# A change to a kernel

A Trainium2 kernel in raw Bass. Each change is traced through the code before it is run; then its result is given, and at the end why.

## The inputs

From the reference program:

~~~python
D_MODEL = 1024
BATCH = 1
SEQ = 512
DEPTH = 2
CTX_LEN = 256
GRID_W = 64
MIX_W = D_MODEL
FOURIER_W = MIX_W // 4
FOURIER_GROUPS = 4
FOURIER_GD = FOURIER_W // FOURIER_GROUPS
POOL_W = MIX_W // 4
POOL_WINDOWS = (2, 4, 8, 16)
POOL_GD = POOL_W // len(POOL_WINDOWS)
ATTN_W = MIX_W - FOURIER_W - POOL_W
QK_DIM = 64
V_DIM = 2 * QK_DIM
N_HEADS = ATTN_W // V_DIM
QK_W = N_HEADS * 2 * QK_DIM
Q_BLOCK = 128
ROPE_THETA = 10000.0
EPS = 1e-6
A_OFF = 0
B_OFF = A_OFF + FOURIER_W
Q_OFF = B_OFF + POOL_W
K_OFF = Q_OFF + QK_W
V_OFF = K_OFF + QK_W
G_OFF = V_OFF + ATTN_W
IN_W = G_OFF + MIX_W
HEAD_DIM = 128
RET_HEADS = D_MODEL // (2 * HEAD_DIM)
RET_DK = HEAD_DIM
RET_DV = HEAD_DIM
HGRN_HEADS = D_MODEL // (2 * HEAD_DIM)
HGRN_DK = HEAD_DIM
HGRN_DV = HEAD_DIM
RET_WIDTH = RET_HEADS * RET_DV
HGRN_WIDTH = HGRN_HEADS * HGRN_DV
MIX_WIDTH = RET_WIDTH + HGRN_WIDTH
RET_QK_W = RET_HEADS * RET_DK
HGRN_QK_W = HGRN_HEADS * HGRN_DK
IN_COLS = sum(SPLIT_SIZES)
D_FF = 2816
def setup_inputs(seed=0):
    out = dict(first_inputs(seed))
    for name, value in second_inputs(seed + 1).items():
        if name != "x":
            out[name + "_2"] = value
    return out
def setup_inputs(seed=0):
    import zlib
    import numpy as np
    out = dict(_drawn_inputs(seed))
    spreads = {}
    factors = {'norm_g': 3.99,
     'qk_norm_g': 8.0,
     'lam_vecs': 4.487,
     'subln_g': 7.383,
     'ret_norm_w_2': 26.189,
     'hgrn_norm_w_2': 27.146,
     'hgrn_lb_logits_2': 8.0,
     'norm1_w_2': 6.784,
     'norm2_w_2': 7.677,
     'ada_b_2': 3.791,
     'conv_b_2': 47.022,
     'final_norm_w_2': 7.33}
    for name, (base, spread) in spreads.items():
        noise = np.random.default_rng([zlib.crc32(name.encode()), seed]).standard_normal(out[name].shape)
        drawn = base * np.exp(spread * noise) if base else spread * noise
        out[name] = jnp.asarray(drawn.astype(out[name].dtype))
    for name, factor in factors.items():
        out[name] = (out[name] * factor).astype(out[name].dtype)
    return out
~~~

## The kernel

This version passes the check below. Parts that the changes do not touch are left out, as marked.

~~~python
import math
from contextlib import contextmanager
import numpy as np
import concourse.bass as bass
from concourse import mybir
F32 = mybir.dt.float32
F32R = mybir.dt.float32r
I32 = mybir.dt.int32
ALU = mybir.AluOpType
ACT = mybir.ActivationFunctionType
AX = mybir.AxisListType.X
ET = mybir.EngineType
P = 128
D = 1024
KT = D // P
TX = 512
TC = 256
TA = TX + TC
EPS = 1e-6
GRID_W = 64
QK = 64
HEADS = 4
FF = 2816
FFH = FF // P // 2
CHUNK_COLS = 256
LEVELS = (1, 2, 4, 8, 16, 32, 64)
SLOT = FFH * P
def tables():
# ... lines 29 to 54 left out
    col = np.tile(np.arange(GRID_W), rows).astype(f4)
# ... lines 56 to 60 left out
    def dft(length):
        k = np.arange(length)
        a = 2 * np.pi * (np.outer(k, k) % length) / length
        c = np.stack([np.cos(a), np.sin(a)]) / math.sqrt(length)
        return c.reshape(2, length // P, P, length).transpose(2, 0, 1, 3).astype(f4)
    out["dft_x"] = dft(TX)
    out["dft_ctx"] = dft(TC)
    def inv_counts(length):
        t_ = np.arange(length)
        r = []
        for w in (2, 4, 8, 16):
            lo, hi = w // 2, w - w // 2 - 1
            a, b = np.clip(t_ - lo, 0, length - 1), np.clip(t_ + hi, 0, length - 1)
            r.append(1.0 / (b - a + 1))
        r = np.array(r)
        return np.repeat(r.reshape(2, 2, 1, length), 64, 2).reshape(2, P, length).transpose(1, 0, 2)
# ... lines 77 to 91 left out
class Engine:
    def __init__(self, nc, e, kind, name, hold=False):
        self.e, self.kind, self.sem, self.n, self.pass_ = e, kind, nc.alloc_semaphore(name), 0, None
        self.hold = nc.alloc_semaphore(name + "_holds") if hold else None
    def wait(self, *tokens):
        for sem, value in tokens:
            self.e.wait_ge(sem, value)
        if self.hold and any(not isinstance(value, int) for _, value in tokens):
            self.e.sem_inc(self.hold, 1)
        return self.e
    def now(self):
        if self.pass_ is None:
            return (self.sem, self.n)
        i, per, base = self.pass_
        return (self.sem, i * per + (base + self.n))
    def did(self, instruction):
        instruction.then_inc(self.sem, 1)
        self.n += 1
        return self.now()
@contextmanager
def passes(nc, n, counts):
    with nc.Fori(0, n, engines=[e.kind for e in counts]) as i:
        for e, per in counts.items():
            e.pass_, e.n = (i, per, e.n), 0
        yield i
        for e, per in counts.items():
            assert e.n == per, (e.kind, "marks in a pass:", e.n, "declared", per)
            e.n, e.pass_ = e.pass_[2] + n * per, None
def pipeline(n, *steps):
    for turn in range(n + len(steps) - 1):
        for s in range(len(steps) - 1, -1, -1):
            if 0 <= turn - s < n:
                steps[s](turn - s)
class Program:
    def __init__(self, nc, dram):
        self.nc, self.dram = nc, dram
        self.T = Engine(nc, nc.tensor, ET.PE, "tensor_progress")
        self.V = Engine(nc, nc.vector, ET.DVE, "vector_progress")
        self.A = Engine(nc, nc.scalar, ET.Activation, "scalar_progress", hold=True)
        self.G = Engine(nc, nc.gpsimd, ET.Pool, "gpsimd_progress")
        self.S = Engine(nc, nc.sync, ET.SP, "sync_progress", hold=True)
# ... lines 133 to 150 left out
        self.h_hi = self.place("h_hi", [P, KT, TA], F32R)
        self.h_lo = self.place("h_lo", [P, KT, TA], F32R)
# ... lines 153 to 160 left out
        self.eps = self.place("eps", [P, 1])
# ... lines 162 to 166 left out
        self.ps = nc.alloc_psum_tensor("ps", [P, 8, 512], F32)
    def place_ring(self, tag, floats):
        self.top = self.ring_base
        self.raw = [self.place(f"w_raw_{tag}{j}", [P, floats]) for j in (0, 1)]
        self.hi = [self.place(f"w_hi_{tag}{j}", [P, floats], F32R) for j in (0, 1)]
        self.lo = [self.place(f"w_lo_{tag}{j}", [P, floats], F32R) for j in (0, 1)]
    def place(self, name, shape, dt=F32, at=None):
        size = 4
        for s in shape[1:]:
            size *= s
        t = self.nc.alloc_sbuf_tensor_at(name, shape, dt, offset=self.top if at is None else at)
        if at is None:
            self.top += (size + 31) // 32 * 32
        return t
    def banks(self, b, n):
        return self.ps[:, :, :].rearrange("p b n -> p (b n)")[:, b * 512:b * 512 + n]
    def load_vectors(self):
        nc, d = self.nc, self.dram
        rows = self.place("vector_rows", [P, 5, P], at=self.lower)
        self.col, self.vectors_dma = {}, nc.alloc_semaphore("vectors_landed")
        plan = []
        r = 0
        def add(name, n, srcs):
            nonlocal r
            if r // P != (r + n - 1) // P:
                r = (r + P - 1) // P * P
            self.col[name] = r
            plan.append((r, n, srcs))
            r += n
        def rows_of(name, n):
            ap = d[name]
            letters = "abc"[:len(ap.shape)]
            flat = ap if len(ap.shape) == 1 else ap.rearrange(f"{' '.join(letters)} -> ({' '.join(letters)})")
            add(name, n, [(slice(0, P), flat.rearrange("(r p) -> r p", p=P))])
# ... lines 201 to 223 left out
    def column(self, name, k=0, n=1):
        return self.colsf[:, self.col[name] + k:self.col[name] + k + n]
# ... lines 226 to 234 left out
    def grant_slots(self, evac):
        for j in (0, 1):
            self.T.e.sem_inc(self.used[j], 1)
            self.G.e.sem_inc(self.split[j], 1)
            evac.e.sem_inc(self.freed[j], 1)
        self.uses = 0
    def round_tile(self, j, use, k):
        self.A.wait((self.landed[j], use * 16), (self.used[j], use))
        self.A.e.activation(self.hi[j][:, 0:k * P], self.raw[j][:, 0:k * P], ACT.Copy).then_inc(self.rounded[j], 1)
    def split_tile(self, j, use, k):
        self.G.wait((self.rounded[j], use))
        self.G.e.tensor_tensor(self.lo[j][:, 0:k * P], self.raw[j][:, 0:k * P], self.hi[j][:, 0:k * P].bitcast(F32),
                               ALU.subtract).then_inc(self.split[j], 1)
    def prime(self, k):
        self.round_tile(0, self.uses + 1, k)
        self.split_tile(0, self.uses + 1, k)
    def linear(self, n, k, source, moving, ready, act_evac, vec_evac=None, act_counts=0, vec_counts=0, then_k=None,
               mod=(), ready_tiles=None):
        nc, T, V, A, G = self.nc, self.T, self.V, self.A, self.G
# ... lines 254 to 269 left out
        with nc.Fori(0, half, engines=[ET.PE]) as i:
            for j in (0, 1):
                nc.tensor.wait_ge(self.split[j], i + (u + 2))
                nc.tensor.wait_ge(self.freed[j], i + (u + 1))
                for q in range(k):
                    if ready_tiles:
                        T.wait(*ready_tiles[q])
                    w_hi = self.hi[j][:, q * P:(q + 1) * P]
                    w_lo = self.lo[j][:, q * P:(q + 1) * P]
# ... lines 279 to 315 left out
    def mod_setup(self):
        self.pool_scratch = self.top
        self.mod_w = [self.place(f"mod_w{s}", [P, KT, CHUNK_COLS]) for s in (0, 1)]
        self.mod_acc = [[self.place(f"mod_acc{s}{v}", [P, CHUNK_COLS]) for v in (0, 1)] for s in (0, 1)]
        for s in (0, 1):
            self.V.e.sem_inc(self.mod_summed[s], 1)
    def mod_chunk(self, slot, source, outs):
        return {"slot": slot, "source": source, "outs": outs}
    def mod_counts(self, m):
        return (KT + 1) * len(m["outs"]) - 1
    def mod_use(self, m, i, add):
        return i + (self.mod_uses[m["slot"]] + add)
    def mod_load(self, m, i):
        s = m["slot"]
        self.S.wait((self.mod_summed[s], self.mod_use(m, i, 1)))
        self.S.e.dma_start(self.mod_w[s][:, :, :], m["source"](i)).then_inc(self.mod_landed[s], 16)
    def mod_sum(self, m, i):
        s, V = m["slot"], self.V
# ... lines 334 to 346 left out
    def mod_turn(self, m, i):
        s = m["slot"]
        self.T.wait((self.mod_summed[s], self.mod_use(m, i, 2)))
        for v in range(len(m["outs"])):
            for q in range(2):
                k = v * 2 + q
                last = self.T.e.matmul(self.ps[:, 7 - s, k:k + 1], self.mod_acc[s][v][:, q * P:(q + 1) * P],
                                       self.ones[:, 0:1], start=True, stop=True)
        last.then_inc(self.mod_turned[s], 1)
    def mod_finish(self, m, i):
        s, V = m["slot"], self.V
        V.wait((self.mod_turned[s], self.mod_use(m, i, 1)))
        for v, (_, out, bias) in enumerate(m["outs"]):
            k = v * 2
            V.did(V.e.tensor_tensor(out(i), self.ps[:, 7 - s, k:k + 2], bias(i), ALU.add))
    def mod_alone(self, n, mods):
        nc = self.nc
        with nc.Fori(0, n, engines=[ET.SP]) as i:
            for m in mods:
                self.mod_load(m, i)
        with nc.Fori(0, n, engines=[ET.PE]) as i:
            for m in mods:
                self.mod_turn(m, i)
        with passes(nc, n, {self.V: sum(self.mod_counts(m) for m in mods)}) as i:
            for m in mods:
                self.mod_sum(m, i)
            for m in mods:
                self.mod_finish(m, i)
        self.mod_last = self.V.now()
        for m in mods:
            self.mod_uses[m["slot"]] += n
    def add_squares(self, x, cut, square):
        V = self.V
        V.wait(V.did(V.e.tensor_tensor(square, x, x, ALU.mult)))
        V.wait(V.did(V.e.tensor_tensor(self.ssq[:, cut], self.ssq[:, cut], square, ALU.add)))
    def norm(self, t, ready, segments, free):
        T, V, A, G = self.T, self.V, self.A, self.G
        rstd, tmp, h = self.norm_buffers
        for e in (T, V, A):
            e.wait(*ready, *free)
        for b in range(0, t, 512):
            last = T.e.matmul(self.ps[:, 4 + b // 512, 0:min(512, t - b)], self.ones, self.ssq[:, b:min(t, b + 512)],
                              start=True, stop=True)
        A.wait(T.did(last))
        V.wait(A.did(A.e.activation(rstd[:, 0:t], self.banks(4, t), ACT.Sqrt, bias=self.eps[:, 0:1], scale=1.0 / D)))
        V.wait(V.did(V.e.reciprocal(rstd[:, 0:t], rstd[:, 0:t])))
        normed, value, hi_done, lo_done = {}, {}, {}, {}
        def scale(k):
            if k >= 3:
                V.wait(hi_done[k - 3], value[k - 3])
            normed[k] = V.did(V.e.tensor_tensor(tmp[k % 3][:, 0:t], self.xT[:, k, 0:t], rstd[:, 0:t], ALU.mult))
        def modulate(k):
            V.wait(normed[k])
            A.wait(normed[k])
            if k >= 3:
                V.wait(lo_done[k - 3])
            for first, count, gain, shift in segments:
                cut = slice(first, first + count)
                value[k] = V.did(V.e.tensor_scalar(h[k % 3][:, cut], tmp[k % 3][:, cut], gain[:, k:k + 1],
                                                   shift[:, k:k + 1], ALU.mult, ALU.add))
                hi_done[k] = A.did(A.e.activation(self.h_hi[:, k, cut], tmp[k % 3][:, cut], ACT.Identity,
                                                  bias=shift[:, k:k + 1], scale=gain[:, k:k + 1]))
        def rest(k):
            e = G if k % 3 else V
            e.wait(value[k], hi_done[k])
            lo_done[k] = e.did(e.e.tensor_tensor(self.h_lo[:, k, 0:t], h[k % 3][:, 0:t],
                                                 self.h_hi[:, k, 0:t].bitcast(F32), ALU.subtract))
        pipeline(KT, scale, modulate, rest)
        return [[hi_done[k], lo_done[k]] for k in range(KT)]
    def split_pair(self, k, cut, value, ready):
        self.A.wait(*ready)
        hh = self.A.did(self.A.e.activation(self.h_hi[:, k, cut], value, ACT.Copy))
        self.G.wait(*ready, hh)
        return self.G.did(self.G.e.tensor_tensor(self.h_lo[:, k, cut], value, self.h_hi[:, k, cut].bitcast(F32),
                                                 ALU.subtract))
X_, C_ = slice(0, TX), slice(TX, TA)
TILE_A, TILE_B, TILE_Q, TILE_K, TILE_V, TILE_G = 0, 2, 4, 8, 12, 16
def load_x(p):
    nc, T, A = p.nc, p.T, p.A
# ... lines 426 to 439 left out
def first_block(p):
    nc, T, V, A, G = p.nc, p.T, p.V, p.A, p.G
# ... lines 442 to 444 left out
    eps = V.did(nc.vector.memset(p.eps[:, :], EPS))
# ... lines 446 to 463 left out
    sub_gain = p.small[:, 8:10]
# ... lines 465 to 475 left out
    groups_in = nc.alloc_semaphore("group_weights_landed")
# ... lines 477 to 483 left out
    def mod1(l, slot, chunk):
        def source(i):
            return w_mod[l].rearrange("(k p) n -> p k n", p=P)[:, :, bass.ds(chunk(i) * CHUNK_COLS, CHUNK_COLS)]
        outs = [(8 * v, lambda i, v=v: p.mod1[:, l, v, bass.ds(chunk(i) * 2, 2)],
                 lambda i: p.colsf[:, bass.ds(chunk(i) * 2 + (p.col["b_mod"] + 24 * l), 2)]) for v in (0, 1)]
        return p.mod_chunk(slot, source, outs)
    def mod2(l, slot, chunk):
        def source(i):
            return ada[l].rearrange("(k p) n -> p k n", p=P)[:, :, bass.ds(chunk(i) * CHUNK_COLS, CHUNK_COLS)]
        return p.mod_chunk(slot, source, [
            (16, lambda i: p.mod2[:, bass.ds(chunk(i) * 2 + 48 * l, 2)],
             lambda i: p.colsf[:, bass.ds(chunk(i) * 2 + (p.col["ada_b_2"] + 48 * l), 2)])])
    V.wait(c_there)
    T.wait(V.now())
    p.mod_alone(6, [mod1(0, 0, lambda i: i * 2), mod1(0, 1, lambda i: i * 2 + 1)])
    proj = p.place("proj", [P, 24, TA])
# ... lines 500 to 511 left out
    for l in range(2):
        update_ctx = l == 0
# ... lines 514 to 522 left out
        h_tiles = p.norm(TA, [*x_ready, V.now()], segments, free)
        def w_in(first):
            return lambda i, j: p.dram["w_in"][l].rearrange("(k p) n -> p k n", p=P)[
                :, :, bass.ds(i * (2 * P) + (first + j) * P, P)]
        def to_proj(first, func, ctx):
            def evac(i, j, use):
                A.wait((p.used[j], use))
                x = A.e.activation(proj[:, bass.ds(i * 2 + (first + j), 1), X_].rearrange("p o t -> p (o t)"),
                                   p.ps[:, j, :], func)
                if ctx:
                    x = A.e.activation(proj[:, bass.ds(i * 2 + (first + j), 1), C_].rearrange("p o t -> p (o t)"),
                                       p.ps[:, 2 + j, 0:TC], func)
                x.then_inc(p.freed[j], 1)
            return evac
        both = [(0, 0, TX), (2, TX, TC)]
        only_x = [(0, 0, TX)]
        if l == 0:
            p.linear(16, KT, w_in(0), both, [], to_proj(0, ACT.Identity, True), then_k=KT, ready_tiles=h_tiles,
                     mod=[mod1(1, 0, lambda i: i), mod2(0, 1, lambda i: i)])
            p.linear(8, KT, w_in(16), both, [], to_proj(16, ACT.Silu, True),
                     mod=[mod1(1, 0, lambda i: i + 8), mod2(0, 1, lambda i: i + 8)])
        else:
            p.linear(8, KT, w_in(0), only_x, [], to_proj(0, ACT.Identity, False), then_k=KT, ready_tiles=h_tiles,
                     mod=[mod2(0, 0, lambda i: i + 12), mod2(1, 1, lambda i: i)])
            p.linear(8, KT, w_in(8), both, [], to_proj(8, ACT.Identity, True), then_k=KT,
                     mod=[mod2(0, 0, lambda i: i + 16), mod2(1, 1, lambda i: i + 4)])
            p.linear(8, KT, w_in(16), only_x, [], to_proj(16, ACT.Silu, False),
                     mod=[mod2(0, 0, lambda i: i + 20), mod2(1, 1, lambda i: i + 8)])
        projected = list(p.banks_read) + [p.mod_last, p.product_done]
        t = TA if update_ctx else TX
        load_tables(p, l, projected)
        qk_done = norm_rope(p, l, proj, qk_gain, projected, gains_ready)
        fourier(p, l, proj, wblk, t, qk_done, groups_ready)
        pool_done = pooling(p, l, proj, wblk, t, qk_done)
        p.S.wait(*pool_done)
        heads_done = attention(p, l, proj, lam, t, pool_done)
        p.prime(KT)
        mixed = mix(p, l, proj, sub_gain, t, heads_done)
        def w_out(i, j):
            return p.dram["w_out"][l].rearrange("(k p) n -> p k n", p=P)[:, :, bass.ds(i * (2 * P) + j * P, P)]
        def residual(i, j, use):
            V.wait((p.used[j], use))
            xk = p.xT[:, bass.ds(i * 2 + j, 1), X_].rearrange("p o t -> p (o t)")
            x = V.e.scalar_tensor_tensor(xk, p.ps[:, j, :], p.mod1[:, l, 0, bass.ds(i * 2 + (16 + j), 1)], xk,
                                         ALU.mult, ALU.add)
            if update_ctx:
                xk = p.xT[:, bass.ds(i * 2 + j, 1), C_].rearrange("p o t -> p (o t)")
                x = V.e.scalar_tensor_tensor(xk, p.ps[:, 2 + j, 0:TC], p.mod1[:, l, 1, bass.ds(i * 2 + (16 + j), 1)],
                                             xk, ALU.mult, ALU.add)
            x.then_inc(p.freed[j], 1)
            V.wait((p.freed[j], use))
            whole = slice(0, TA if update_ctx else TX)
            p.add_squares(flat(p.xT[:, bass.ds(i * 2 + j, 1), whole]), whole, square[:, whole])
        V.wait(*mixed)
        V.wait(V.did(V.e.memset(p.ssq[:, 0:t], 0.0)))
        mods = ([mod2(1, 1, lambda i: i + 12)] if l == 0 else
                [mod2(1, 0, lambda i: i + 16), mod2(1, 1, lambda i: i + 20)])
        p.linear(8, KT, w_out, both if update_ctx else only_x, mixed, lambda i, j, use: None, residual, vec_counts=4,
                 then_k=KT if l == 0 else None, mod=mods)
        x_ready, free = [*p.banks_read, V.now()], [*p.banks_read, p.mod_last, p.product_done, *mixed]
    return x_ready
def load_tables(p, l, ready):
    if l == 0:
        p.tables_in = p.nc.alloc_semaphore("tables_landed")
    p.dft_x = p.place(f"dft_x{l}", [P, 2, 4, TX], at=p.lower)
    p.dft_ctx = p.place(f"dft_ctx{l}", [P, 2, 2, TC], at=p.lower + 16384)
    p.inv_count = p.place(f"inv_count{l}", [P, 2, TA], at=p.lower + 20480)
    p.S.wait(*ready)
    p.S.e.dma_start(p.dft_x[:, :, :, :], p.dram["dft_x"]).then_inc(p.tables_in, 16)
    p.S.e.dma_start(p.dft_ctx[:, :, :, :], p.dram["dft_ctx"]).then_inc(p.tables_in, 16)
    p.S.e.dma_start(p.inv_count[:, :, :], p.dram["inv_count"]).then_inc(p.tables_in, 16)
    p.tables_ready = (p.tables_in, 48 * (l + 1))
    p.scratch = p.lower + 26624
def flat(ap):
    return ap.rearrange("p o t -> p (o t)")
def norm_rope(p, l, proj, qk_gain, ready, gains_ready):
    T, V, A, G, base = p.T, p.V, p.A, p.G, p.scratch
    sq = [p.place(f"qk_sq{l}{j}", [P, TA], at=base + j * 3072) for j in range(3)]
    rs = [p.place(f"qk_rs{l}{j}", [P, TA], at=base + 9216 + j * 3072) for j in range(3)]
    for e in (A, V, T, G):
        e.wait(*ready, gains_ready)
    with passes(p.nc, 2, {T: 8, V: 16, A: 8, G: 4}) as i:
        start = [e.now() for e in (T, V, A, G)]
        for e in (T, V, A, G):
            e.wait(*start)
        tile = [flat(proj[:, bass.ds(i * 4 + (TILE_Q + k), 1), :]) for k in range(4)]
        tile_x = [flat(proj[:, bass.ds(i * 4 + (TILE_Q + k), 1), X_]) for k in range(4)]
        squared, summed, rooted, normed, turned, cosine, done = ({} for _ in range(7))
        def square(k):
            if k >= 3:
                A.wait(done[k - 3])
            squared[k] = A.did(A.e.activation(sq[k % 3][:, :], tile[k], ACT.Square))
        def total(k):
            b = 3 * (k % 2)
            T.wait(squared[k])
            if k >= 2:
                T.wait(rooted[k - 2])
            T.e.matmul(p.ps[:, b, :], p.ones_half, sq[k % 3][:, 0:TX], start=True, stop=True)
            summed[k] = T.did(T.e.matmul(p.ps[:, b + 1, 0:TC], p.ones_half, sq[k % 3][:, TX:TA], start=True,
                                         stop=True))
        def root(k):
            A.wait(summed[k])
            rooted[k] = A.did(A.e.activation(rs[k % 3][:, :], p.banks(3 * (k % 2), TA), ACT.Sqrt,
                                             bias=p.eps[:, 0:1], scale=1.0 / QK))
        def norm(k):
            V.wait(rooted[k])
            V.wait(V.did(V.e.reciprocal(rs[k % 3][:, :], rs[k % 3][:, :])))
            normed[k] = V.did(V.e.scalar_tensor_tensor(tile[k], tile[k], qk_gain[:, l, bass.ds(i * 4 + k, 1)],
                                                       rs[k % 3][:, :], ALU.mult, ALU.mult))
        def turn(k):
            T.wait(normed[k])
            if k >= 2:
                T.wait(done[k - 2])
            turned[k] = T.did(T.e.matmul(p.ps[:, 3 * (k % 2) + 2, :], p.rot_axial, tile_x[k], start=True, stop=True))
            G.wait(normed[k], summed[k])
            cosine[k] = G.did(G.e.tensor_tensor(sq[k % 3][:, 0:TX], tile_x[k], p.rope[:, 0, :], ALU.mult))
        def combine(k):
            V.wait(turned[k], normed[k])
            s = V.did(V.e.tensor_tensor(rs[k % 3][:, 0:TX], p.ps[:, 3 * (k % 2) + 2, :], p.rope[:, 1, :], ALU.mult))
            V.wait(s, cosine[k])
            done[k] = V.did(V.e.tensor_tensor(tile_x[k], sq[k % 3][:, 0:TX], rs[k % 3][:, 0:TX], ALU.add))
        def total_root(k):
            total(k)
            root(k)
        def norm_turn(k):
            norm(k)
            turn(k)
        pipeline(4, square, total_root, norm_turn, combine)
    return [e.now() for e in (T, V, A, G)]
def fourier(p, l, proj, wblk, t, ready, groups_ready):
    T, A, base = p.T, p.A, p.scratch
# ... lines 654 to 658 left out
    for g in range(2):
        for s, m in enumerate((p.dft_c, p.dft_ns)):
            last = T.e.matmul(p.ps[:, 6, (2 * g + s) * P:(2 * g + s + 1) * P], m, wblk[:, l, 1, g, :],
                              start=True, stop=True)
    A.wait(T.did(last))
    folded = A.did(A.e.activation(cw[:, :, :, :].rearrange("p g s n -> p (g s n)"), p.ps[:, 6, :], ACT.Copy))
# ... lines 665 to 673 left out
    for first, length, tab in ((0, TX, p.dft_x), (TX, TC, p.dft_ctx)):
        if first >= t:
            continue
        T.wait(A.now())
        moved = []
        for g in range(2):
# ... lines 680 to 693 left out
def pooling(p, l, proj, wblk, t, ready):
    T, V, A, base = p.T, p.V, p.A, p.pool_scratch
# ... lines 696 to 725 left out
    for first, length, g in parts:
        cut = slice(first, first + length)
        T.wait(*done[first, g], A.now())
        A.wait(T.did(T.e.matmul(p.ps[:, 6 + g, 0:length], wblk[:, l, 0, g, :], mean[:, g, cut], start=True, stop=True)))
        A.did(A.e.activation(proj[:, TILE_B + g, cut], p.ps[:, 6 + g, 0:length], ACT.Copy,
                             scale=p.column("pool_scale", 2 * l + g)))
    return [V.now(), A.now(), T.now()]
def attention(p, l, proj, neg_lam, t, ready):
    T, V, A, G, base = p.T, p.V, p.A, p.G, p.lower
# ... lines 735 to 746 left out
    with passes(p.nc, HEADS, {T: 1 + 3 * n + outs, V: 2 + 7 * n, A: 2 + 3 * n + outs}) as i:
# ... lines 748 to 755 left out
        def keys(q):
            return (0, TA) if q < TX // P else (TX, TC)
# ... lines 758 to 784 left out
        def combine(q):
            count, s, b = keys(q)[1], st[:, q % 2, :], q % 2
            V.wait(exps[2 * q], exps[2 * q + 1])
            V.wait(V.did(V.e.reciprocal(s[:, 6:8], s[:, 4:6])))
            V.wait(V.did(V.e.tensor_scalar(prob[b][1][:, 0:count], prob[b][1][:, 0:count], s[:, 7:8],
                                           neg_lam[:, l:l + 1], ALU.mult, ALU.mult)))
            combined[q] = V.did(V.e.scalar_tensor_tensor(prob[b][0][:, 0:count], prob[b][0][:, 0:count], s[:, 6:7],
                                                         prob[b][1][:, 0:count], ALU.mult, ALU.add))
        def transpose(q):
            first, count = keys(q)
            b, k0 = q % 2, first // P
            T.wait(combined[q], moved[q - 1] if q else v_ready)
            for k in range(count // P):
                last = T.e.transpose(p.banks(6, count)[:, k * P:(k + 1) * P], prob[b][0][:, k * P:(k + 1) * P], p.ident)
            turned[q] = T.did(last)
            A.wait(turned[q])
            moved[q] = A.did(A.e.activation(pt[:, k0:k0 + count // P, q * P:(q + 1) * P],
                                            p.banks(6, count).rearrange("p (k n) -> p k n", n=P), ACT.Copy))
        T.wait(q_in, k_in)
        scores(0)
        T.wait(v_in)
        for k in range(TA // P):
            last = T.e.transpose(p.banks(6, TA)[:, k * P:(k + 1) * P], vt[:, k * P:(k + 1) * P], p.ident)
        A.wait(T.did(last))
        v_ready = A.did(A.e.activation(v[:, :, :].rearrange("p k n -> p (k n)"), p.banks(6, TA), ACT.Copy))
        softmax(0)
        for q in range(1, queries + 1):
# ... lines 812 to 817 left out
        for out, (first, count, k0) in enumerate(((0, TX, 0), (TX, TC, TX // P))[:outs]):
# ... lines 819 to 823 left out
            A.did(A.e.activation(flat(proj[:, bass.ds(i + TILE_Q, 1), first:first + count]),
                                 p.ps[:, 6 + out, 0:count], ACT.Copy))
    return [e.now() for e in (T, V, A)]
def mix(p, l, proj, sub_gain, t, ready):
    T, V, A, G, base = p.T, p.V, p.A, p.G, p.mix_scratch
    sq = [p.place(f"m_sq{l}{b}", [P, TA], at=base + 3072 * b) for b in range(3)]
    rs = [p.place(f"m_rs{l}{b}", [P, TA], at=base + 9216 + 3072 * b) for b in range(3)]
    for e in (T, V, A, G):
        e.wait(*ready)
    heads = [(proj[:, TILE_Q + h, 0:t], sub_gain[:, l:l + 1], proj[:, TILE_G + 4 + h, 0:t]) for h in range(HEADS)]
    plain = [(proj[:, tile, 0:t], None, proj[:, TILE_G + k, 0:t])
             for k, tile in enumerate((TILE_A, TILE_A + 1, TILE_B, TILE_B + 1))]
    return norm_gate_split(p, heads + plain, [4, 5, 6, 7, 0, 1, 2, 3], t, [s[:, 0:t] for s in sq], [r[:, 0:t] for r in rs])
def norm_gate_split(p, items, tiles, t, sq, rs):
    T, V, A, G = p.T, p.V, p.A, p.G
    squared, summed, rooted, scaled, gated, hi, lo = ({} for _ in range(7))
    def square(k):
        o, gain, _ = items[k]
        if gain is not None:
            if k >= 3:
                A.wait(summed[k - 3])
            squared[k] = A.did(A.e.activation(sq[k % 3], o, ACT.Square))
    def total(k):
        if k in squared:
            b = 2 * (k % 3)
            T.wait(squared[k])
            if k >= 3:
                T.wait(rooted[k - 3])
            for c in range(0, t, 512):
                w = min(512, t - c)
                last = T.e.matmul(p.ps[:, b + c // 512, 0:w], p.ones, sq[k % 3][:, c:c + w], start=True, stop=True)
            summed[k] = T.did(last)
    def root(k):
        if k in squared:
            A.wait(summed[k])
            if k >= 3:
                A.wait(scaled[k - 3])
            rooted[k] = A.did(A.e.activation(rs[k % 3], p.banks(2 * (k % 3), t), ACT.Sqrt, bias=p.eps[:, 0:1],
                                             scale=1.0 / P))
    def scale(k):
        o, gain, _ = items[k]
        if k in squared:
            V.wait(rooted[k])
            V.wait(V.did(V.e.reciprocal(rs[k % 3], rs[k % 3])))
            scaled[k] = V.did(V.e.scalar_tensor_tensor(o, o, gain, rs[k % 3], ALU.mult, ALU.mult))
    def gate(k):
        o, _, g = items[k]
        if k in scaled:
            V.wait(scaled[k])
        gated[k] = V.did(V.e.tensor_tensor(o, o, g, ALU.mult))
    def high(k):
        A.wait(gated[k])
        hi[k] = A.did(A.e.activation(p.h_hi[:, tiles[k], 0:t], items[k][0], ACT.Copy))
    def low(k):
        G.wait(gated[k], hi[k])
        lo[k] = G.did(G.e.tensor_tensor(p.h_lo[:, tiles[k], 0:t], items[k][0], p.h_hi[:, tiles[k], 0:t].bitcast(F32),
                                        ALU.subtract))
    pipeline(len(items), square, total, root, scale, gate, high, low)
    return [V.now(), A.now(), G.now()]
RQ, RK, RV, RG, HQ, HF, HI, HG = range(0, 32, 4)
SH1, SC1, G1, SH2, SC2, G2 = range(0, 48, 8)
def second_block(p):
    nc, T, V, A, G, S = p.nc, p.T, p.V, p.A, p.G, p.S
    p.place_ring("second", SLOT)
    rope = p.place("rope_half", [P, 2, TX])
    decay = p.place("decay", [P, HEADS, TX])
    masks = p.place("level_masks", [P, 8, P], I32)
    vec = p.place("layer_vectors", [P, 176])
    bounds = p.place("lower_bounds", [P, 2, HEADS])
    proj = p.place("proj_second", [P, 32, TX])
    room = p.top - 32 * TX * 4
# ... lines 895 to 901 left out
    conv_linear = nc.alloc_semaphore("conv_linear")
    conv_silu = nc.alloc_semaphore("conv_silu")
    tables_in = nc.alloc_semaphore("second_tables_landed")
# ... lines 905 to 909 left out
    for l in range(2):
        V.wait(t)
        V.did(V.e.tensor_tensor(e[:, 4 * l:4 * l + 4], lg[:, 4 * l:4 * l + 4], mx, ALU.subtract))
    A.wait(V.now())
    t = A.did(A.e.activation(e, e, ACT.Exp))
    V.wait(t)
    t = V.did(V.e.tensor_tensor(tot, e[:, 0:4], e[:, 4:8], ALU.add))
# ... lines 917 to 919 left out
    for l in range(2):
        V.did(V.e.tensor_tensor(e[:, 4 * l:4 * l + 4], e[:, 4 * l:4 * l + 4], tot, ALU.mult))
    V.wait(V.now())
    t = V.did(V.e.tensor_tensor(mx, e[:, 0:4], e[:, 4:8], ALU.add))
    V.did(V.e.tensor_tensor(bounds[:, 0, :], e[:, 0:4], e[:, 0:4], ALU.subtract))
    V.wait(t)
    V.did(V.e.tensor_tensor(bounds[:, 1, :], mx, e[:, 0:4], ALU.subtract))
    for en in (V, A, T, G, S):
        en.wait(V.now(), (tables_in, 48))
    layer_sems = [x.sem for x in (T, V, A, G)] + [A.hold, S.hold, conv_linear, conv_silu,
                  *p.landed, *p.rounded, *p.split, *p.used, *p.freed]
    def new_layer():
        nc.all_engine_barrier()
        for s in layer_sems:
            G.e.sem_clear(s)
        nc.all_engine_barrier()
    new_layer()
    with nc.Fori(0, 2) as l:
# ... lines 938 to 941 left out
        fields, at = {}, 0
        def take(name, src, n):
            nonlocal at
            fields[name] = vec[:, at:at + n]
            V.did(V.e.tensor_copy(vec[:, at:at + n], src))
            at += n
# ... lines 948 to 955 left out
        take("lb", bounds[:, bass.ds(l, 1), :].rearrange("p o h -> p (o h)"), 4)
        V.wait(V.now())
        gains = p.small[:, 32:48]
        keep = p.small[:, 48:52]
        mod = fields["mod"]
        V.did(V.e.scalar_tensor_tensor(gains[:, 0:8], mod[:, SC1:SC1 + 8], 1.0, fields["norm1"], ALU.add, ALU.mult))
        V.did(V.e.scalar_tensor_tensor(gains[:, 8:16], mod[:, SC2:SC2 + 8], 1.0, fields["norm2"], ALU.add, ALU.mult))
        vectors = V.did(V.e.tensor_scalar(keep, fields["lb"], -1.0, 1.0, ALU.mult, ALU.add))
        def columns_of(name, first):
            def source(i, j):
                return p.dram[name].rearrange("l (k p) n -> p l k n", p=P)[
                    :, bass.ds(l, 1), :, bass.ds(i * (2 * P) + (first + j) * P, P)].rearrange("p o k n -> p (o k) n")
            return source
        p.prime(KT)
        V.wait(vectors); A.wait(vectors)
        h_tiles = p.norm(TX, [vectors], [(0, TX, gains[:, 0:8], mod[:, SH1:SH1 + 8])], [])
        only_x = [(0, 0, TX)]
        def to_proj(first, func):
            def evac(i, j, use):
                A.wait((p.used[j], use))
                A.e.activation(flat(proj[:, bass.ds(i * 2 + (first + j), 1), :]), p.ps[:, j, :],
                               func).then_inc(p.freed[j], 1)
            return evac
        for first, n, func in ((0, 12, ACT.Identity), (12, 8, ACT.Silu), (20, 8, ACT.Identity), (28, 4, ACT.Silu)):
            p.linear(n, KT, columns_of("w_in_2", first), only_x, [],
                     to_proj(first, func), then_k=KT, ready_tiles=h_tiles if first == 0 else None)
        projected = [*p.banks_read, p.product_done]
        retention_done = retention(p, proj, rope, decay, projected)
        hgrn_done = hgrn(p, proj, masks, fields["lb"], keep, retention_done)
        mixed = mix_heads(p, proj, fields, hgrn_done)
        def residual(gate, squares):
            def evac(i, j, use):
                V.wait((p.used[j], use))
                xk = flat(p.xT[:, bass.ds(i * 2 + j, 1), X_])
                V.e.scalar_tensor_tensor(xk, p.ps[:, j, :], vec[:, bass.ds(i * 2 + (gate + j), 1)], xk,
                                         ALU.mult, ALU.add).then_inc(p.freed[j], 1)
                V.wait((p.freed[j], use))
                if squares:
                    p.add_squares(xk, X_, square[:, :])
            return evac
        V.wait(*mixed)
        V.wait(V.did(V.e.memset(p.ssq[:, X_], 0.0)))
        p.linear(8, KT, columns_of("w_out_2", 0), only_x, mixed, lambda i, j, use: None, residual(G1, True),
                 vec_counts=4, then_k=KT)
        h_tiles = p.norm(TX, [*p.banks_read, V.now()], [(0, TX, gains[:, 8:16], mod[:, SH2:SH2 + 8])],
                         [*p.banks_read, p.product_done, *mixed])
        for half in range(2):
            u, done0 = p.uses, half * FFH
            act_free = [p.product_done]
            def gate_val(i, j, half=half):
                name = ("w_gate_2", "w_val_2")[j]
                return p.dram[name].rearrange("l (k p) n -> p l k n", p=P)[
                    :, bass.ds(l, 1), :, bass.ds(i * P + half * FFH * P, P)].rearrange("p o k n -> p (o k) n")
            def conv_col(i, k, half=half):
                at_ = k * 22 + half * FFH
                base = 48 + 8 + 8 + 4 + 4 + 22
                return vec[:, bass.ds(i + (base + at_), 1)]
            def bias_col(i, half=half):
                return vec[:, bass.ds(i + (48 + 8 + 8 + 4 + 4 + half * FFH), 1)]
            def act_side(i, j, use, u=u):
                if j == 0:
                    A.wait((p.used[0], use), (p.freed[1], use - 1))
                    A.e.activation(conv[:, :], p.ps[:, 0, :], ACT.Identity, bias=bias_col(i),
                                   scale=conv_col(i, 2)).then_inc(conv_linear, 1)
                else:
                    A.wait((p.freed[0], use))
                    A.e.activation(conv[:, :], conv[:, :], ACT.Silu).then_inc(conv_silu, 1)
            def vec_side(i, j, use, done0=done0):
                if j == 0:
                    V.wait((conv_linear, i + (done0 + 1)))
# ... lines 1026 to 1028 left out
                    V.e.scalar_tensor_tensor(conv[:, 2:TX], p.ps[:, 0, 0:TX - 2], conv_col(i, 0), conv[:, 2:TX],
                                             ALU.mult, ALU.add).then_inc(p.freed[0], 1)
                else:
                    V.wait((conv_silu, i + (done0 + 1)), (p.used[1], use))
                    V.e.tensor_tensor(actf[:, :], conv[:, :], p.ps[:, 1, :], ALU.mult).then_inc(p.freed[1], 1)
                    V.wait((p.freed[1], use))
                    hi_t, lo_t = (flat(x[:, bass.ds(i, 1), :]) for x in (act_hi, act_lo))
                    t = V.did(V.e.tensor_copy(hi_t, actf[:, :]))
# ... lines 1037 to 1042 left out
            def down(i, j, half=half):
                return p.dram["w_down_2"].rearrange("l (k p) n -> p l k n", p=P)[
                    :, bass.ds(l, 1), half * FFH:(half + 1) * FFH, bass.ds(i * (2 * P) + j * P, P)].rearrange(
                    "p o k n -> p (o k) n")
# ... lines 1047 to 1060 left out
def retention(p, proj, rope, decay, ready):
    T, V, A, G, base = p.T, p.V, p.A, p.G, p.lower
    q = [p.place(f"r_{n}", [P, TX], at=base + 2048 * k) for k, n in enumerate(("q", "k"))]
    t2 = [p.place(f"r_t{k}", [P, TX], at=base + 4096 + 2048 * k) for k in range(2)]
    vt = p.place("r_vt", [P, TX], at=base + 8192)
    v = p.place("r_v", [P, 4, P], at=base + 10240)
    st = p.place("r_st", [P, 4, TX], at=base + 12288)
    for e in (T, V, A, G):
        e.wait(*ready)
    with passes(p.nc, HEADS, {T: 8, V: 10, A: 2, G: 1}) as i:
        start = [T.now(), V.now(), A.now(), G.now()]
        for e in (T, V, A, G):
            e.wait(*start)
        v_in = G.did(G.e.tensor_copy(vt[:, :], flat(proj[:, bass.ds(i + RV, 1), :])))
        rotated = []
        for k, tile in enumerate((RQ, RK)):
            x = flat(proj[:, bass.ds(i + tile, 1), :])
            turned = T.did(T.e.matmul(p.ps[:, 5 + k, :], p.rot_half, x, start=True, stop=True))
            a = V.did(V.e.tensor_tensor(q[k][:, :], x, rope[:, 0, :], ALU.mult))
            V.wait(turned)
            b = V.did(V.e.tensor_tensor(t2[k][:, :], p.ps[:, 5 + k, :], rope[:, 1, :], ALU.mult))
            V.wait(a, b)
            rotated.append(V.did(V.e.tensor_tensor(q[k][:, :], q[k][:, :], t2[k][:, :], ALU.add)))
        T.wait(v_in)
        for k in range(4):
            last = T.e.transpose(p.ps[:, 7, k * P:(k + 1) * P], vt[:, k * P:(k + 1) * P], p.ident)
        A.wait(T.did(last))
        v_ready = A.did(A.e.activation(v[:, :, :].rearrange("p k n -> p (k n)"), p.ps[:, 7, :], ACT.Copy))
        T.wait(*rotated)
        decayed = []
        for j in range(4):
            w = TX - j * P
            s = T.did(T.e.matmul(p.ps[:, j, 0:w], q[1][:, j * P:(j + 1) * P], q[0][:, j * P:TX], start=True, stop=True))
            V.wait(s)
            decayed.append(V.did(V.e.tensor_tensor(st[:, j, 0:w], p.ps[:, j, 0:w],
                                                   decay[:, bass.ds(i, 1), 0:w].rearrange("p o t -> p (o t)"),
                                                   ALU.mult)))
        T.wait(v_ready)
        for j in range(4):
            T.wait(decayed[j])
            last = T.e.matmul(p.ps[:, 4, j * P:TX], v[:, j, :], st[:, j, 0:TX - j * P], start=(j == 0), stop=(j == 3))
        A.wait(T.did(last))
        A.did(A.e.activation(flat(proj[:, bass.ds(i + RQ, 1), :]), p.ps[:, 4, :], ACT.Copy))
    return [T.now(), V.now(), A.now(), G.now()]
def hgrn(p, proj, masks, lb, keep, ready):
    T, V, A, G, base = p.T, p.V, p.A, p.G, p.lower
    N = HEADS * TX
# ... lines 1108 to 1138 left out
    for level in range(len(LEVELS) + 1):
# ... lines 1140 to 1167 left out
        scored[level] = T.did(last)
        V.wait(scored[level], zero, *([taken[level - 1]] if level else []))
        taken[level] = V.did(V.e.copy_predicated(
            diag[:, :].rearrange("p (c n) -> p c n", n=P),
# ... lines 1172 to 1198 left out
    for h in range(HEADS):
        for c in range(2):
            at = 4 * h * P
            last = T.e.matmul(p.ps[:, 4 + h, c * 256:(c + 1) * 256], kl[:, at + c * P:at + (c + 1) * P],
                              ql[:, at + 2 * P:at + 4 * P], start=True, stop=True)
    A.wait(T.did(last), scored[7])
    far_in = A.did(A.e.activation(far, p.banks(4, N), ACT.Copy))
    T.wait(near_in, far_in, taken[7])
    sources = lambda h, tq: (
        [(k, far[:, h * TX + k * 256 + (tq - 2) * P:][:, 0:P]) for k in (0, 1)] if tq >= 2 else []) + (
        [(tq - 1, near[:, (2 * h + tq // 2) * P:][:, 0:P])] if tq % 2 else []) + [
        (tq, diag[:, (4 * h + tq) * P:][:, 0:P])]
    for h in range(HEADS):
        for tq in range(4):
            terms = sources(h, tq)
            for n, (k, s) in enumerate(terms):
                last = T.e.matmul(p.ps[:, h, tq * P:(tq + 1) * P], v[:, h, k, :], s, start=(n == 0),
                                  stop=(n == len(terms) - 1))
        A.wait(T.did(last))
        A.did(A.e.activation(proj[:, HQ + h, :], p.ps[:, h, :], ACT.Copy))
    return [T.now(), V.now(), A.now(), G.now()]
def mix_heads(p, proj, fields, ready):
    T, V, A, G = p.T, p.V, p.A, p.G
    for e in (T, V, A, G):
        e.wait(*ready)
    items = [(proj[:, RQ + h, :], fields["head_gain_r"][:, h:h + 1], proj[:, RG + h, :]) for h in range(HEADS)] + \
            [(proj[:, HQ + h, :], fields["head_gain_h"][:, h:h + 1], proj[:, HG + h, :]) for h in range(HEADS)]
    return norm_gate_split(p, items, range(8), TX, [proj[:, RK + b, :] for b in range(3)],
                           [proj[:, RK + 3 + b, :] for b in range(3)])
def final_norm(p, proj):
    T, V, A, S = p.T, p.V, p.A, p.S
    rs = proj[:, 2, :]
    y = [proj[:, 3 + b, :] for b in (0, 1)]
    rows = proj[:, 8:16, :].rearrange("p a t -> p (a t)").rearrange("p (t d) -> p t d", d=D)
    A.wait(T.did(T.e.matmul(p.ps[:, 0, :], p.ones, p.ssq[:, X_], start=True, stop=True)))
    V.wait(A.did(A.e.activation(rs, p.ps[:, 0, :], ACT.Sqrt, bias=p.eps[:, 0:1], scale=1.0 / D)))
    V.wait(V.did(V.e.reciprocal(rs, rs)))
    turned, copied = [], []
    for k in range(KT):
        b = k % 2
        if k >= 2:
            V.wait(turned[k - 2])
            T.wait(copied[k - 2])
        T.wait(V.did(V.e.scalar_tensor_tensor(y[b], p.xT[:, k, X_], p.column("final_norm_w_2", k), rs,
                                              ALU.mult, ALU.mult)))
        for t in range(4):
            last = T.e.transpose(p.ps[:, 2 + b, t * P:(t + 1) * P], y[b][:, t * P:(t + 1) * P], p.ident)
        turned.append(T.did(last))
        A.wait(turned[-1])
        copied.append(A.did(A.e.activation(rows[:, :, k * P:(k + 1) * P],
                                           p.ps[:, 2 + b, :].rearrange("p (t n) -> p t n", n=P), ACT.Copy)))
    S.wait(A.now())
    S.e.dma_start(p.dram["out"].rearrange("b (t p) d -> p (b t) d", p=P), rows).then_inc(p.out_stored, 16)
    S.wait((p.out_stored, 16))
def kernel(**inputs):
    import concourse.bacc as bacc
    from concourse.bass_utils import run_bass_kernel_spmd as run
    nc = bacc.Bacc("TRN2", target_bir_lowering=False, num_devices=1)
    arrays = {k: np.ascontiguousarray(v) for k, v in inputs.items()}
    arrays.update(tables())
    dram = {k: nc.dram_tensor(f"in_{k}", v.shape, mybir.dt.from_np(v.dtype), kind="ExternalInput").ap()
            for k, v in arrays.items()}
    dram["out"] = nc.dram_tensor("out", (1, TX, D), F32, kind="ExternalOutput").ap()
    p = Program(nc, dram)
# ... lines 1263 to 1265 left out
    second_block(p)
    r = run(nc, [{f"in_{k}": v for k, v in arrays.items()}], core_ids=[0])
    return r.results[0]["out"]
~~~

## The check

Each version is built for the chip and then run in the instruction-level simulator with its race detector on. The run must end, and the outputs must be finite and agree with the reference within bounds. A version can fail by a data race, a semaphore race, a deadlock, NaN or inf, wrong values, a read of memory that it has not written, or a refusal by the build. The simulator fills memory that was never written with NaN and refuses most reads of bytes that still belong to an earlier tile.

## Change 1, to the kernel above

~~~diff
--- before.py
+++ after.py
@@ -379,6 +379,10 @@
         V = self.V
         V.wait(V.did(V.e.tensor_tensor(square, x, x, ALU.mult)))
         V.wait(V.did(V.e.tensor_tensor(self.ssq[:, cut], self.ssq[:, cut], square, ALU.add)))
+    def logarithm(self, out, total, n):
+        return self.A.did(self.A.e.activation(out, total, ACT.Ln, bias=self.eps[:, 0:1], scale=1.0 / n))
+    def inverse_root(self, x):
+        return self.A.did(self.A.e.activation(x, x, ACT.Exp, scale=-0.5))
     def norm(self, t, ready, segments, free):
         T, V, A, G = self.T, self.V, self.A, self.G
         rstd, tmp, h = self.norm_buffers
@@ -388,8 +392,8 @@
             last = T.e.matmul(self.ps[:, 4 + b // 512, 0:min(512, t - b)], self.ones, self.ssq[:, b:min(t, b + 512)],
                               start=True, stop=True)
         A.wait(T.did(last))
-        V.wait(A.did(A.e.activation(rstd[:, 0:t], self.banks(4, t), ACT.Sqrt, bias=self.eps[:, 0:1], scale=1.0 / D)))
-        V.wait(V.did(V.e.reciprocal(rstd[:, 0:t], rstd[:, 0:t])))
+        A.wait(self.logarithm(rstd[:, 0:t], self.banks(4, t), D))
+        V.wait(self.inverse_root(rstd[:, 0:t]))
         normed, value, hi_done, lo_done = {}, {}, {}, {}
         def scale(k):
             if k >= 3:
@@ -557,7 +561,7 @@
         p.S.wait(*pool_done)
         heads_done = attention(p, l, proj, lam, t, pool_done)
         p.prime(KT)
-        mixed = mix(p, l, proj, sub_gain, t, heads_done)
+        h_tiles, mixed = mix(p, l, proj, sub_gain, t, heads_done)
         def w_out(i, j):
             return p.dram["w_out"][l].rearrange("(k p) n -> p k n", p=P)[:, :, bass.ds(i * (2 * P) + j * P, P)]
         def residual(i, j, use):
@@ -577,7 +581,8 @@
         V.wait(V.did(V.e.memset(p.ssq[:, 0:t], 0.0)))
         mods = ([mod2(1, 1, lambda i: i + 12)] if l == 0 else
                 [mod2(1, 0, lambda i: i + 16), mod2(1, 1, lambda i: i + 20)])
-        p.linear(8, KT, w_out, both if update_ctx else only_x, mixed, lambda i, j, use: None, residual, vec_counts=4,
+        p.linear(8, KT, w_out, both if update_ctx else only_x, [], lambda i, j, use: None, residual, vec_counts=4,
+                 ready_tiles=h_tiles,
                  then_k=KT if l == 0 else None, mod=mods)
         x_ready, free = [*p.banks_read, V.now()], [*p.banks_read, p.mod_last, p.product_done, *mixed]
     return x_ready
@@ -601,7 +606,7 @@
     rs = [p.place(f"qk_rs{l}{j}", [P, TA], at=base + 9216 + j * 3072) for j in range(3)]
     for e in (A, V, T, G):
         e.wait(*ready, gains_ready)
-    with passes(p.nc, 2, {T: 8, V: 16, A: 8, G: 4}) as i:
+    with passes(p.nc, 2, {T: 8, V: 12, A: 12, G: 4}) as i:
         start = [e.now() for e in (T, V, A, G)]
         for e in (T, V, A, G):
             e.wait(*start)
@@ -622,11 +627,10 @@
                                          stop=True))
         def root(k):
             A.wait(summed[k])
-            rooted[k] = A.did(A.e.activation(rs[k % 3][:, :], p.banks(3 * (k % 2), TA), ACT.Sqrt,
-                                             bias=p.eps[:, 0:1], scale=1.0 / QK))
+            rooted[k] = p.logarithm(rs[k % 3][:, :], p.banks(3 * (k % 2), TA), QK)
         def norm(k):
-            V.wait(rooted[k])
-            V.wait(V.did(V.e.reciprocal(rs[k % 3][:, :], rs[k % 3][:, :])))
+            A.wait(rooted[k])
+            V.wait(p.inverse_root(rs[k % 3][:, :]))
             normed[k] = V.did(V.e.scalar_tensor_tensor(tile[k], tile[k], qk_gain[:, l, bass.ds(i * 4 + k, 1)],
                                                        rs[k % 3][:, :], ALU.mult, ALU.mult))
         def turn(k):
@@ -833,22 +837,23 @@
     heads = [(proj[:, TILE_Q + h, 0:t], sub_gain[:, l:l + 1], proj[:, TILE_G + 4 + h, 0:t]) for h in range(HEADS)]
     plain = [(proj[:, tile, 0:t], None, proj[:, TILE_G + k, 0:t])
              for k, tile in enumerate((TILE_A, TILE_A + 1, TILE_B, TILE_B + 1))]
-    return norm_gate_split(p, heads + plain, [4, 5, 6, 7, 0, 1, 2, 3], t, [s[:, 0:t] for s in sq], [r[:, 0:t] for r in rs])
-def norm_gate_split(p, items, tiles, t, sq, rs):
+    return norm_gate_split(p, plain + heads, t, [s[:, 0:t] for s in sq], [r[:, 0:t] for r in rs])
+def norm_gate_split(p, items, t, sq, rs):
     T, V, A, G = p.T, p.V, p.A, p.G
+    bank = lambda k: 4 + 2 * (k % 2)
     squared, summed, rooted, scaled, gated, hi, lo = ({} for _ in range(7))
     def square(k):
         o, gain, _ = items[k]
         if gain is not None:
-            if k >= 3:
+            if k - 3 in squared:
                 A.wait(summed[k - 3])
             squared[k] = A.did(A.e.activation(sq[k % 3], o, ACT.Square))
     def total(k):
         if k in squared:
-            b = 2 * (k % 3)
+            b = bank(k)
             T.wait(squared[k])
-            if k >= 3:
-                T.wait(rooted[k - 3])
+            if k - 2 in squared:
+                T.wait(rooted[k - 2])
             for c in range(0, t, 512):
                 w = min(512, t - c)
                 last = T.e.matmul(p.ps[:, b + c // 512, 0:w], p.ones, sq[k % 3][:, c:c + w], start=True, stop=True)
@@ -856,15 +861,14 @@
     def root(k):
         if k in squared:
             A.wait(summed[k])
-            if k >= 3:
+            if k >= 3 and k - 3 in squared:
                 A.wait(scaled[k - 3])
-            rooted[k] = A.did(A.e.activation(rs[k % 3], p.banks(2 * (k % 3), t), ACT.Sqrt, bias=p.eps[:, 0:1],
-                                             scale=1.0 / P))
+            rooted[k] = p.logarithm(rs[k % 3], p.banks(bank(k), t), P)
     def scale(k):
         o, gain, _ = items[k]
         if k in squared:
-            V.wait(rooted[k])
-            V.wait(V.did(V.e.reciprocal(rs[k % 3], rs[k % 3])))
+            A.wait(rooted[k])
+            V.wait(p.inverse_root(rs[k % 3]))
             scaled[k] = V.did(V.e.scalar_tensor_tensor(o, o, gain, rs[k % 3], ALU.mult, ALU.mult))
     def gate(k):
         o, _, g = items[k]
@@ -873,13 +877,13 @@
         gated[k] = V.did(V.e.tensor_tensor(o, o, g, ALU.mult))
     def high(k):
         A.wait(gated[k])
-        hi[k] = A.did(A.e.activation(p.h_hi[:, tiles[k], 0:t], items[k][0], ACT.Copy))
+        hi[k] = A.did(A.e.activation(p.h_hi[:, k, 0:t], items[k][0], ACT.Copy))
     def low(k):
         G.wait(gated[k], hi[k])
-        lo[k] = G.did(G.e.tensor_tensor(p.h_lo[:, tiles[k], 0:t], items[k][0], p.h_hi[:, tiles[k], 0:t].bitcast(F32),
+        lo[k] = G.did(G.e.tensor_tensor(p.h_lo[:, k, 0:t], items[k][0], p.h_hi[:, k, 0:t].bitcast(F32),
                                         ALU.subtract))
     pipeline(len(items), square, total, root, scale, gate, high, low)
-    return [V.now(), A.now(), G.now()]
+    return [[hi[k], lo[k]] for k in range(len(items))], [V.now(), A.now(), G.now()]
 RQ, RK, RV, RG, HQ, HF, HI, HG = range(0, 32, 4)
 SH1, SC1, G1, SH2, SC2, G2 = range(0, 48, 8)
 def second_block(p):
@@ -982,7 +986,7 @@
         projected = [*p.banks_read, p.product_done]
         retention_done = retention(p, proj, rope, decay, projected)
         hgrn_done = hgrn(p, proj, masks, fields["lb"], keep, retention_done)
-        mixed = mix_heads(p, proj, fields, hgrn_done)
+        h_tiles, mixed = mix_heads(p, proj, fields, hgrn_done)
         def residual(gate, squares):
             def evac(i, j, use):
                 V.wait((p.used[j], use))
@@ -995,8 +999,8 @@
             return evac
         V.wait(*mixed)
         V.wait(V.did(V.e.memset(p.ssq[:, X_], 0.0)))
-        p.linear(8, KT, columns_of("w_out_2", 0), only_x, mixed, lambda i, j, use: None, residual(G1, True),
-                 vec_counts=4, then_k=KT)
+        p.linear(8, KT, columns_of("w_out_2", 0), only_x, [], lambda i, j, use: None, residual(G1, True),
+                 vec_counts=4, then_k=KT, ready_tiles=h_tiles)
         h_tiles = p.norm(TX, [*p.banks_read, V.now()], [(0, TX, gains[:, 8:16], mod[:, SH2:SH2 + 8])],
                          [*p.banks_read, p.product_done, *mixed])
         for half in range(2):
@@ -1223,7 +1227,7 @@
         e.wait(*ready)
     items = [(proj[:, RQ + h, :], fields["head_gain_r"][:, h:h + 1], proj[:, RG + h, :]) for h in range(HEADS)] + \
             [(proj[:, HQ + h, :], fields["head_gain_h"][:, h:h + 1], proj[:, HG + h, :]) for h in range(HEADS)]
-    return norm_gate_split(p, items, range(8), TX, [proj[:, RK + b, :] for b in range(3)],
+    return norm_gate_split(p, items, TX, [proj[:, RK + b, :] for b in range(3)],
                            [proj[:, RK + 3 + b, :] for b in range(3)])
 def final_norm(p, proj):
     T, V, A, S = p.T, p.V, p.A, p.S
@@ -1231,8 +1235,8 @@
     y = [proj[:, 3 + b, :] for b in (0, 1)]
     rows = proj[:, 8:16, :].rearrange("p a t -> p (a t)").rearrange("p (t d) -> p t d", d=D)
     A.wait(T.did(T.e.matmul(p.ps[:, 0, :], p.ones, p.ssq[:, X_], start=True, stop=True)))
-    V.wait(A.did(A.e.activation(rs, p.ps[:, 0, :], ACT.Sqrt, bias=p.eps[:, 0:1], scale=1.0 / D)))
-    V.wait(V.did(V.e.reciprocal(rs, rs)))
+    A.wait(p.logarithm(rs, p.ps[:, 0, :], D))
+    V.wait(p.inverse_root(rs))
     turned, copied = [], []
     for k in range(KT):
         b = k % 2
~~~

### Trace

1. The diff in order.
 - Two helpers on the scalar engine: `logarithm` (Ln, bias `eps`, scale 1/n) and `inverse_root` (in-place Exp, scale -0.5), each one mark on A.
 - `norm`: Sqrt plus vector reciprocal becomes the helpers, on `rstd` and banks 4 up.
 - `first_block`: `mix` returns tile tokens; the w_out `linear` gets `[]` for `mixed` and `ready_tiles=h_tiles`.
 - `norm_rope`: declared marks V 16 to 12, A 8 to 12; the helpers on `rs`.
 - `mix`/`norm_gate_split`: items become `plain + heads`, `tiles` goes, banks become `4 + 2 * (k % 2)`, three guards change, two lists are returned.
 - `second_block`: the same change for `w_out_2`; `mix_heads` drops an argument.
 - `final_norm`: the helpers on `rs`.

2. Do the helpers compute the same value? Ln(s/n + eps), then Exp(-0.5·that), is (s/n + eps)^-0.5, the old reciprocal of the root. `eps` is positive and s is a sum of squares, so Ln never gets zero or less. Scales are immediates, and `eps` is a [P,1] pointer as before. PSUM reads and SBUF writes are legal for the scalar engine. An Exp without a bias argument already occurs in `A.e.activation(e, e, ACT.Exp)`. The Trainium skill's ScalarE page gives one table set holding exp and ln, and bounds exp at a few hundred ULP, about 2e-5 relative at worst. Values stay plausible.

3. `norm`: is the in-place Exp ordered after Ln on the same engine? `A.wait(self.logarithm(...))` waits on Ln's own completion mark, then `V.wait(self.inverse_root(...))` holds the vector engine until Exp completes. Every later `rstd` read is in `scale(k)` on V. `final_norm` has the same pair, and its y multiplies on V come later. Both close.

4. `norm_rope` marks for one pass, four items: T has `summed` 4 and `turned` 4, so 8. V has `normed` 4, `s` 4, `done` 4, so 12. A has `squared` 4, Ln 4, Exp 4, so 12. G has 4. All match, so `assert e.n == per` holds.

5. `norm_rope` hazards on `rs`. Each turn issues combine(t-3), norm_turn(t-2), total_root(t-1), square(t). Turn 2 on A: Exp(0), Ln(1), Square(2). Turn 3: Exp(1), Ln(2), Square(3). Turn 4: Exp(2), Ln(3). Ln(3) rewrites `rs[0]`, last touched by combine(0) on V. Is A behind that? `square(3)` puts `A.wait(done[0])` on A in turn 3, before Ln(3). Could this cycle? done[0] needs turned[0] and cosine[0], which need normed[0], which needs Exp(0) from turn 2. Nothing after Square(3) is needed.
 Tokens in the pass are register expressions, so `A.wait` also raises `hold`; that is a separate semaphore, and no printed line waits on it.

6. `mix` order. The old list paired heads with tiles 4..7 and plain with 0..3; the new list is plain then heads with index k, the same destination tiles. Gains and gates stay inside each tuple. `mix_heads` used `range(8)`, so k is unchanged.

7. Guards in `norm_gate_split` for `mix`, where only k = 4..7 are squared. Turn order: low(t-6), high(t-5), gate(t-4), scale(t-3), root(t-2), total(t-1), square(t).
 - square(7), turn 7: 4 is in `squared`, and summed[4] came in turn 5; `sq[1]` is safe.
 - total(6), turn 7: waits rooted[4], created by root(4) in turn 6; bank pair 4-5 is free. total(4) and total(5) need no bank wait inside the function.
 - root(7), turn 9: waits scaled[4], from scale(4) in turn 7; `rs[1]` is safe.
 - For `mix_heads` all eight are squared: square(3) waits summed[0], total(2) waits rooted[0], root(3) waits scaled[0], total(7) waits rooted[5].
 No token is used before its creation.

8. Could the added Exp on A deadlock? In turn t, A issues high(t-5), Exp(t-3), Ln(t-2), Square(t). high(t-5) waits gated[t-5], issued on V in turn t-1 behind scale(t-5), whose Exp was on A in turn t-2. Ln(t-2) waits scaled[t-5], also from turn t-2. All of A's waits point to earlier turns, so no cycle appears.

9. First use of banks 4-7. Widths: t = 768 from bank 6 ends at 3072 + 768 = 3840 of 4096 floats; each matmul stays in one bank. Earlier accesses are attention's banks 4-7 or hgrn's `far` copy from banks 4-7. Both callers run `e.wait(*ready)` on T, A, V and G with the previous stage's tokens before any total.

10. Removed `mixed` from `linear`. Its consuming lines are left out in part; the printed loop has `T.wait(*ready_tiles[q])` before tile q's weights. Each entry is `[hi[k], lo[k]]`, the two writers of `h_hi[:, k]` and `h_lo[:, k]`. Tokens are integers, since both callers sit outside `passes`. Repeated waits on growing counters are harmless.

11. Does early matmul work collide with scalar reads of PSUM? `both` uses banks 0..3 (j and 2+j), while Ln now reads 4..7. With the old banks 0..5 it would have met them; the new `bank` separates them. Old users of 0..3 are behind the entry waits of step 9.
 `mod_turn` writes banks 7 and 6, however. Could it run while Ln(7) reads bank 6 or 7? Its placement is left out. It first waits `(self.mod_summed[s], self.mod_use(m, i, 2))`. The initial grant gives 1, so the extra count must come from the current chunk's sum on V. That sum is traced after `V.wait(*mixed)`, which includes A.now() after every Ln. Any placement is therefore ordered.

12. Other consumers of `mixed`. The residual and the `ssq` memset follow the kept `V.wait(*mixed)`; `free` and the second `norm` still list it. A's round and G's split in `linear` follow high and low on their queues. Weight tiles use ring buffers; the first is primed before `mix` by `p.prime(KT)`, and the second block primes through `then_k`. Mod loads on S stay behind `p.S.wait(*pool_done)`. Whether the unseen head of `linear` also held S or A on `ready` is not shown; no printed access needs it, given these waits.

13. Weighing. No fault follows from the printed lines. The riskiest new access is the early w_out product beside the remaining Ln reads of banks 4-7, with mod sums in 6 and 7; it is closed by `bank = lambda k: 4 + 2 * (k % 2)`, by `T.wait(*ready_tiles[q])` and by the chain through `V.wait(*mixed)` to `mod_summed`. The remaining doubt is the hidden part of `linear` and the logarithm's accuracy. The forecast is a pass.

Verdict before the run: it passes the check (chance of passing: 87 in 100).

### Result

The version passed the check.

## Why change 1 passed

A near version failed with a data race:

~~~text
PsumBankConflict: PSUM bank conflict (core 0): PE WRITE(ps) and the earlier Activation READ(ps) both use PSUM bank 0, partitions 0-31, and nothing orders them: the earlier instruction is Activation instruction #246 and engine PE is only synchronized with Activation instructions through #243.
Prior Instruction I-2763 : ACT Activation wait:S[tensor_progress]>=132 out=[dt.float32@m_rs00_2698_set:[[768, 128], [1, 768]]] in=[dt.float32@ps_set:[[4096, 128], [1, 768]], dt.float32@eps_57_set:[[1, 128], [1, 1]], 0.0078125, 0] func=ActivationFunctionType.Ln  update:S[scalar_progress]++1
[cut]
~~~

From that version to this one:

~~~diff
--- before.py
+++ after.py
@@ -841,4 +841,5 @@
 def norm_gate_split(p, items, t, sq, rs):
     T, V, A, G = p.T, p.V, p.A, p.G
+    bank = lambda k: 4 + 2 * (k % 2)
     squared, summed, rooted, scaled, gated, hi, lo = ({} for _ in range(7))
     def square(k):
@@ -850,8 +851,8 @@
     def total(k):
         if k in squared:
-            b = 2 * (k % 3)
+            b = bank(k)
             T.wait(squared[k])
-            if k - 3 in squared:
-                T.wait(rooted[k - 3])
+            if k - 2 in squared:
+                T.wait(rooted[k - 2])
             for c in range(0, t, 512):
                 w = min(512, t - c)
@@ -863,5 +864,5 @@
             if k >= 3 and k - 3 in squared:
                 A.wait(scaled[k - 3])
-            rooted[k] = p.logarithm(rs[k % 3], p.banks(2 * (k % 3), t), P)
+            rooted[k] = p.logarithm(rs[k % 3], p.banks(bank(k), t), P)
     def scale(k):
         o, gain, _ = items[k]
~~~

The riskiest edit replaces `mixed` with `[]` plus `ready_tiles=h_tiles` in the w_out `linear`. Previously `mixed`, which contains `A.now()`, was handed in as `ready`. Once `total(7)` has been issued ahead of it on the tensor queue, the product can now start on tile 0 as soon as `hi[0]` and `lo[0]` are done, while later items are still being normalised.

That product writes banks 0 and 1, plus 2 and 3 for the context (`both`; `residual` reads `p.ps[:, j, :]` and `p.ps[:, 2 + j, 0:TC]`). `bank = lambda k: 4 + 2 * (k % 2)` puts every root's sum in 4-5 or 6-7, so the two do not meet. With two pairs, reuse is guarded by `T.wait(rooted[k - 2])`.

The near version kept `2 * (k % 3)`. The message names an Ln into `m_rs00`, scale 0.0078125, reading 768 floats from bank 0: item k = 6, since 6 % 3 = 0. PE was synchronised only through Activation #243, and that read is #246. The message does not print the PE instruction, but the code leaves one candidate. The function's last sum, `total(7)`, wrote banks 2 and 3 in that version, and `mod_turn` writes banks 6 and 7, so the later write to bank 0 belongs to the w_out product. The message covers only the first block and says nothing of the second block's product.

The deciding rule, in the message and in the Trainium skill's PSUM page, is that two engines using one bank and quadrant need an order. The page gives a hardware error for a collision.

The trace in hindsight. The forecast was right. Step 11 decided it: product in banks 0..3, Ln in 4..7, where the old banks 0..5 would have met. That is exactly the near version's failure.

Step 2 has one false number: "a few hundred ULP, about 2e-5 relative at worst". The skill's budget for exp is 400 ULP, about 4.8e-5; 2e-5 corresponds to the measured 165 ULP. The other counts hold: 12 marks on V and 12 on A, 3840 of 4096 floats, and the turn numbers of steps 5, 7 and 8.

Step 11 rests on the left-out `mod_sum` adding one count per chunk on V, and steps 10 and 12 on the hidden lines of `linear`. The run settles both doubts, and the logarithm's accuracy, for the simulator and these inputs only.

To carry over. When a matmul's wait for a whole stage is narrowed to per-tile tokens, list the PSUM banks that stage's remaining items still read and compare them with the banks the matmul writes; per-tile tokens order the SBUF operands, not those reads.
